# A change to a kernel

A Trainium2 kernel in Tile. Each change is traced through the code before it is run; then its result is given, and at the end why.

## The inputs

From the reference program:

~~~python
D_MODEL = 1024
BATCH = 1
SEQ = 512
DEPTH = 1
CHUNK = 64
Q_BLOCK = 128
HEAD_DIM = 64
H_DIFF = 4
H_FOX = 6
H_CHUNK = 6
N_PREV_CHUNKS = 8
REL_CLIP = 128
D_FF = 2816
CONV_WIDTH = 3
PLE_DIM = 256
EPS = 1e-6
NEG_INF = -1e30
W_DIFF = H_DIFF * HEAD_DIM
W_FOX = H_FOX * HEAD_DIM
W_CHUNK = H_CHUNK * HEAD_DIM
MIX_WIDTH = W_DIFF + W_FOX + W_CHUNK
IN_SIZES = (W_DIFF,) * 5 + (W_FOX,) * 3 + (H_FOX,) + (W_CHUNK,) * 3
IN_COLS = sum(IN_SIZES)
IN_SPLITS = tuple(int(c) for c in np.cumsum(IN_SIZES)[:-1])
ALIBI_SLOPES = tuple(2.0 ** (-8.0 * (h + 1) / H_DIFF) for h in range(H_DIFF))
kernel_name = "hymba_style_chunk_causal_hybrid_block"
_drawn_inputs = setup_inputs
def setup_inputs(seed: int = 0) -> dict:
    key = jax.random.key(seed)
    ks = jax.random.split(key, 20)
    f32 = jnp.float32
    nrm = lambda k, shape, s: jax.random.normal(k, shape, f32) * s
    gain = lambda k, shape: 1.0 + 0.05 * jax.random.normal(k, shape, f32)
    return {
        "x": jax.random.normal(ks[0], (BATCH, SEQ, D_MODEL), f32),
        "p": jax.random.normal(ks[1], (DEPTH, BATCH, SEQ, PLE_DIM), f32),
        "ln_mix": gain(ks[2], (DEPTH, D_MODEL)),
        "w_in": nrm(ks[3], (DEPTH, D_MODEL, IN_COLS), D_MODEL ** -0.5),
        "qk_gain": gain(ks[4], (DEPTH, 6, HEAD_DIM)),
        "lam_params": nrm(ks[5], (DEPTH, 4, HEAD_DIM), 0.1),
        "subln_gain": gain(ks[6], (DEPTH, HEAD_DIM)),
        "fgate_bias": jax.random.uniform(ks[7], (DEPTH, H_FOX), f32, 1.0, 4.0),
        "rel_bias": nrm(ks[8], (DEPTH, H_CHUNK, 2 * REL_CLIP + 1), 0.1),
        "w_out": nrm(ks[9], (DEPTH, MIX_WIDTH, D_MODEL), MIX_WIDTH ** -0.5),
        "ln_ffn": gain(ks[10], (DEPTH, D_MODEL)),
        "w_up": nrm(ks[11], (DEPTH, D_MODEL, 2 * D_FF), D_MODEL ** -0.5),
        "conv_w": nrm(ks[12], (DEPTH, CONV_WIDTH, 2 * D_FF), CONV_WIDTH ** -0.5),
        "conv_b": nrm(ks[13], (DEPTH, 2 * D_FF), 0.02),
        "w_down": nrm(ks[14], (DEPTH, D_FF, D_MODEL), D_FF ** -0.5),
        "ln_ple": gain(ks[15], (DEPTH, D_MODEL)),
        "w_ple_gate": nrm(ks[16], (DEPTH, D_MODEL, D_MODEL), D_MODEL ** -0.5),
        "w_ple_proj": nrm(ks[17], (DEPTH, PLE_DIM, D_MODEL), PLE_DIM ** -0.5),
    }
def setup_inputs(seed=0):
    import zlib
    import numpy as np
    out = dict(_drawn_inputs(seed))
    spreads = {}
    factors = {'subln_gain': 2.674, 'rel_bias': 8.0, 'conv_b': 4.475, 'ln_ple': 21.549}
    for name, (base, spread) in spreads.items():
        noise = np.random.default_rng([zlib.crc32(name.encode()), seed]).standard_normal(out[name].shape)
        drawn = base * np.exp(spread * noise) if base else spread * noise
        out[name] = __import__('jax').numpy.asarray(drawn.astype(out[name].dtype))
    for name, factor in factors.items():
        out[name] = (out[name] * factor).astype(out[name].dtype)
    return out
~~~

## The kernel

This version passes the check below.

~~~python
from contextlib import ExitStack
import concourse.bass as bass
import concourse.tile as tile
from concourse import mybir
from concourse.masks import make_identity
from concourse._compat import with_exitstack
F32 = mybir.dt.float32
F32R = mybir.dt.float32r
BF16 = mybir.dt.bfloat16
AF = mybir.ActivationFunctionType
ALU = mybir.AluOpType
AX = mybir.AxisListType
P = 128
D = 1024
S = 512
NT = S // P
KD = D // P
HD = 64
FF = 2816
NF = FF // P
PLE = 256
EPS = 1e-6
NEG = -1e30
CLIP = 128
NREL = 2 * CLIP + 1
LAM0 = 0.2
SLOPES = [2.0 ** (-8.0 * (h + 1) / 4) for h in range(4)]
IN_COLS = 3590
@with_exitstack
def kernel_body(ctx: ExitStack, tc: tile.TileContext, x, p, ln_mix, w_in, qk_gain,
                             lam_params, subln_gain, fgate_bias, rel_bias, w_out, ln_ffn, w_up,
                             conv_w, conv_b, w_down, ln_ple, w_ple_gate, w_ple_proj, out):
    nc = tc.nc
    x = x[0]
    p = p[0, 0]
    out = out[0]
    w_in, w_out, w_up, w_down = w_in[0], w_out[0], w_up[0], w_down[0]
    w_ple_gate, w_ple_proj = w_ple_gate[0], w_ple_proj[0]
    def f32(ap):
        return ap.bitcast(F32)
    cp = ctx.enter_context(tc.tile_pool(name="cp", bufs=1))
    dp = ctx.enter_context(tc.tile_pool(name="dp", bufs=1, space=bass.MemoryType.DRAM))
    ps = ctx.enter_context(tc.tile_pool(name="ps", bufs=1, space=bass.MemoryType.PSUM))
    class PE:
        pinned = False
        def matmul(self, *a, **k):
            ins = nc.tensor.matmul(*a, **k)
            if self.pinned:
                tc.keep_in_program_order(ins)
        def transpose(self, *a, **k):
            ins = nc.tensor.transpose(*a, **k)
            if self.pinned:
                tc.keep_in_program_order(ins)
    pe = PE()
    def bank(tag, name):
        return ps.tile([P, 512], F32, tag=tag, bufs={"z": 2, "s": 2, "t": 3, "o": 1}[tag], name=name)
    h = cp.tile([P, NT, D], F32, tag="h", name="h")
    Th = [cp.tile([P, 4, S], F32R, tag=f"Th{g}", name=f"Th{g}") for g in range(2)]
    Tl = [cp.tile([P, 4, S], F32R, tag=f"Tl{g}", name=f"Tl{g}") for g in range(2)]
    ident = cp.tile([P, P], F32, tag="ident", name="ident")
    make_identity(nc, ident)
    nhalf = cp.tile([P, 8], F32, tag="nhalf", name="nhalf")
    nc.vector.memset(nhalf, -0.5)
    onec = cp.tile([P, 1], F32, tag="onec", name="onec")
    nc.vector.memset(onec, 1.0)
    rstd = cp.tile([P, NT, 4], F32, tag="rstd", name="rstd")
    WARM = 6
    cols0 = cp.tile([P, 104], F32, tag="cols0", name="cols0")
    cols1 = cp.tile([P, 96], F32, tag="cols1", name="cols1")
    def load_gain(pool, tag, rtag, bufs, vec, name):
        g = pool.tile([P, D], F32, tag=tag, bufs=bufs, name=name)
        row = pool.tile([1, D], F32, tag=rtag, bufs=bufs, name=name + "_row")
        nc.sync.dma_start(out=row, in_=vec.unsqueeze(0))
        nc.gpsimd.partition_broadcast(g, row)
        return g
    pi = ctx.enter_context(tc.tile_pool(name="pi", bufs=1))
    W = {"pool": pi, "n": 768, "raw": 4, "hi": 8, "lo": 8}
    def load_w(src_fn, nk, m, n, name, eng=nc.vector, gain=None, later=False):
        wp, we = W["pool"], W["n"]
        raw = wp.tile([P, we], F32, tag="wraw", bufs=W["raw"], name=f"{name}_r")
        for dst, src in src_fn(raw):
            nc.sync.dma_start(out=dst, in_=src)
        hi = wp.tile([P, we], F32R, tag="whi", bufs=W["hi"], name=f"{name}_h")
        lo = wp.tile([P, we], F32R, tag="wlo", bufs=W["lo"], name=f"{name}_l")
        hv, lv = (t[:, : nk * n].rearrange("p (k c) -> p k c", k=nk) for t in (hi, lo))
        rv = raw[:, : nk * m].rearrange("p (k c) -> p k c", k=nk)
        if later:
            def split():
                nc.scalar.copy(hv[:, :, :m], rv)
                eng.tensor_tensor(out=lv[:, :, :m], in0=rv, in1=f32(hv[:, :, :m]), op=ALU.subtract)
                return hv, lv
            return split
        if gain is not None and eng is nc.gpsimd:
            for k in range(nk):
                eng.tensor_scalar(rv[:, k], rv[:, k], gain[:, k : k + 1], 1.0, ALU.mult, ALU.mult)
        if gain is None or eng is nc.gpsimd:
            nc.scalar.copy(hv[:, :, :m], rv)
            eng.tensor_tensor(out=lv[:, :, :m], in0=rv, in1=f32(hv[:, :, :m]), op=ALU.subtract)
        else:
            for k in range(nk):
                hk, lk, rk = (v[:, k, :m] for v in (hv, lv, rv))
                nc.scalar.activation(hk, rk, AF.Copy, scale=gain[:, k : k + 1])
                nc.vector.scalar_tensor_tensor(lk, rk, gain[:, k : k + 1], f32(hk), ALU.mult, ALU.subtract)
        return hv, lv
    def load_rect(w, k0, nk, c0, ncol, name, eng=nc.vector, gain=None):
        rows = w[k0 * P : (k0 + nk) * P, c0 : c0 + ncol].rearrange("(k p) c -> p k c", p=P)
        return load_w(lambda raw: [(raw[:, : nk * ncol].rearrange("p (k c) -> p k c", k=nk), rows)],
                      nk, ncol, ncol, name, eng, gain)
    def mm3(acc, ah, al, bh, bl, first, last):
        pe.matmul(acc, ah, bh, start=first, stop=False)
        pe.matmul(acc, ah, bl, start=False, stop=False)
        pe.matmul(acc, al, bh, start=False, stop=last)
    def token_stats(t, src, junk):
        r = rstd[:, t, :]
        nc.scalar.activation(junk, src, AF.Square, accum_out=r[:, 0:1])
        nc.gpsimd.tensor_scalar(r[:, 1:2], r[:, 0:1], 1.0 / D, EPS, ALU.mult, ALU.add)
        nc.gpsimd.tensor_tensor(out=r[:, 2:3], in0=r[:, 1:2], in1=nhalf[:, 0:1], op=ALU.pow)
        nc.gpsimd.tensor_scalar(r[:, 3:4], r[:, 2:3], r[:, 2:3], 1.0 / HD, ALU.mult, ALU.mult)
    def split_cols(src, t, g, name, gain=None):
        pt = bank("t", f"{name}_t{t}_{g}")
        for k in range(4):
            pe.transpose(pt[:, k * P : (k + 1) * P], src[:, k * P : (k + 1) * P], ident)
        v = pt.rearrange("p (k c) -> p k c", k=4)
        dh = Th[g][:, :, t * P : (t + 1) * P]
        dl = Tl[g][:, :, t * P : (t + 1) * P]
        if gain is None:
            nc.scalar.copy(dh, v)
            nc.vector.tensor_tensor(out=dl, in0=v, in1=f32(dh), op=ALU.subtract)
            return
        gk = [gain[:, 4 * g + k : 4 * g + k + 1] for k in range(4)]
        for k in range(4):
            nc.scalar.activation(dh[:, k], v[:, k], AF.Copy, scale=gk[k])
        for k in range(4):
            nc.vector.scalar_tensor_tensor(dl[:, k], v[:, k], gk[k], f32(dh[:, k]), ALU.mult, ALU.subtract)
    def tcol(T, k, t):
        return T[k // 4][:, k % 4, t * P : (t + 1) * P]
    p1 = tc.tile_pool(name="p1", bufs=1, side="right")
    ap = p1.__enter__()
    oall = ap.tile([P, 6, S], F32, tag="oall", name="oall")
    def in_w(c0, stride, ngrp, extra, name, pool_kk=()):
        n = ngrp * P + extra
        m = ngrp * P
        res = []
        for kk in range(KD // 2):
            def fn(raw, kk=kk):
                v = raw[:, : 2 * m].rearrange("p (k g c) -> p k g c", k=2, g=ngrp)
                return [(v[:, k], bass.AP(w_in.tensor, w_in.offset + (2 * kk + k) * P * IN_COLS + c0,
                                          [[IN_COLS, P], [stride, ngrp], [1, P]])) for k in range(2)]
            def load(later=False, kk=kk, fn=fn):
                if later:
                    return load_w(fn, 2, m, n, f"{name}_{kk}", nc.vector, None, True)
                hi, lo = load_w(fn, 2, m, n, f"{name}_{kk}", nc.gpsimd if kk in pool_kk else nc.vector)
                if extra:
                    src = wfg[:, 2 * kk : 2 * kk + 2, :]
                    nc.scalar.copy(hi[:, :, m:n], src)
                    nc.vector.tensor_tensor(out=lo[:, :, m:n], in0=src, in1=f32(hi[:, :, m:n]), op=ALU.subtract)
                return hi, lo
            res.append(load)
        return res, n
    def load_x(t, c=slice(0, D)):
        nc.sync.dma_start(out=h[:, t, c], in_=x[t * P : (t + 1) * P, c])
    gmix = cp.tile([P, KD], F32, tag="gmix", name="gmix")
    gmix_r = oall[0:KD, 2, NREL : NREL + P]
    nc.scalar.dma_start(out=gmix_r, in_=ln_mix[0].rearrange("(k p) -> k p", p=P))
    nc.scalar.preload_act_table_set("natural_log_exp_and_others")
    first_w, _ = in_w(0, 512, 3, 0, "A0")
    load_x(0, slice(0, S))
    first_w = [first_w[0](True), load_x(0, slice(S, D)), *(w(True) for w in first_w[1:])]
    del first_w[1]
    for t in range(1, NT):
        load_x(t)
    pe.pinned = True
    wm = bank("t", "warm")
    for _ in range(WARM):
        pe.transpose(wm[:, 0:P], ident, ident)
    pe.transpose(wm[:, P : P + KD], gmix_r, ident[0:KD, 0:KD])
    nc.scalar.copy(gmix, wm[:, P : P + KD])
    def first_norm(t):
        for g in range(2):
            split_cols(h[:, t, g * S : (g + 1) * S], t, g, "n1", gmix)
            yield
        token_stats(t, h[:, t, :], ap.tile([P, D], BF16, tag="e3", bufs=2, name=f"n1_sq{t}"))
    with tc.manual_schedule(engines={mybir.EngineType.Activation, mybir.EngineType.DVE}):
        n0 = first_norm(0)
        next(n0)
        ws0 = [first_w[0]()]
        for _ in range(WARM):
            pe.transpose(wm[:, 0:P], ident, ident)
        next(n0)
        ws0 += [w() for w in first_w[1:]]
        for _ in n0:
            pass
    first_w = ws0
    rows0 = ap.tile([P, P], F32, tag="e0", bufs=2, name="rows0")
    rows1 = ap.tile([P, P], F32, tag="e0", bufs=2, name="rows1")
    nc.vector.memset(rows0, 0.0)
    nc.vector.memset(rows1, 0.0)
    tc.keep_in_program_order(nc.gpsimd.dma_start(out=rows0[0:6, :].rearrange("r (j c) -> r j c", j=2),
                        in_=bass.AP(qk_gain.tensor, qk_gain.offset, [[HD, 6], [0, 2], [1, HD]])))
    tc.keep_in_program_order(nc.gpsimd.dma_start(out=rows0[6:7, :].rearrange("r (j c) -> r j c", j=2),
                        in_=bass.AP(subln_gain.tensor, subln_gain.offset, [[HD, 1], [0, 2], [1, HD]])))
    tc.keep_in_program_order(nc.gpsimd.dma_start(out=rows0[8:96, :], in_=conv_w[0, 0:2].rearrange("w (f p) -> (w f) p", p=P)))
    tc.keep_in_program_order(nc.gpsimd.dma_start(out=rows0[96:104, :], in_=ln_ple[0].rearrange("(k p) -> k p", p=P)))
    tc.keep_in_program_order(nc.gpsimd.dma_start(out=rows1[8:52, :], in_=conv_w[0, 2].rearrange("(f p) -> f p", p=P)))
    tc.keep_in_program_order(nc.gpsimd.dma_start(out=rows1[52:96, :], in_=conv_b[0].rearrange("(f p) -> f p", p=P)))
    fgb = ap.tile([P, 6], F32, tag="fgb", name="fgb")
    tc.keep_in_program_order(nc.gpsimd.dma_start(out=fgb, in_=bass.AP(fgate_bias.tensor, fgate_bias.offset, [[0, P], [1, 6]])))
    lam_t = ap.tile([P, 4, HD], F32, tag="e1", bufs=2, name="lam_t")
    tc.keep_in_program_order(nc.gpsimd.dma_start(out=lam_t, in_=bass.AP(lam_params.tensor, lam_params.offset, [[0, P], [HD, 4], [1, HD]])))
    relt = oall[0:6, 2, 0:NREL]
    tc.keep_in_program_order(nc.gpsimd.dma_start(out=relt, in_=rel_bias[0]))
    gq = cp.tile([P, 8], F32, tag="gq", name="gq")
    def columns():
        pc = bank("t", "pc")
        pe.transpose(pc[:, 0:P], rows0, ident)
        pe.transpose(pc[:, P : 2 * P], rows1, ident)
        nc.vector.tensor_copy(cols0, pc[:, 0:104])
        nc.vector.tensor_copy(cols1, pc[:, P : P + 96])
        nc.gpsimd.tensor_scalar(gq[:, 0:6], cols0[:, 0:6], HD ** -0.5, 1.0, ALU.mult, ALU.mult)
        nc.gpsimd.tensor_scalar(gq[:, 6:7], cols0[:, 6:7], 1.0 - LAM0, 1.0, ALU.mult, ALU.mult)
        yield
    lam_p = ap.tile([P, 2, HD], F32, tag="e0", bufs=2, name="lam_p")
    nc.vector.tensor_tensor(out=lam_p[:, 0, :], in0=lam_t[:, 0, :], in1=lam_t[:, 1, :], op=ALU.mult)
    nc.vector.tensor_tensor(out=lam_p[:, 1, :], in0=lam_t[:, 2, :], in1=lam_t[:, 3, :], op=ALU.mult)
    lam_s = ap.tile([P, 4], F32, tag="lams", name="lam_s")
    nc.vector.tensor_reduce(out=lam_s[:, 0:2], in_=lam_p, axis=AX.X, op=ALU.add)
    nc.scalar.activation(lam_s[:, 2:4], lam_s[:, 0:2], AF.Exp)
    nlam = ap.tile([P, 1], F32, tag="nlam", name="nlam")
    nc.vector.tensor_tensor(out=nlam, in0=lam_s[:, 3:4], in1=lam_s[:, 2:3], op=ALU.subtract)
    nc.gpsimd.tensor_scalar(nlam, nlam, -LAM0, 1.0, ALU.add, ALU.mult)
    EU = 640
    rel_x = dp.tile([6, P, 640], F32, tag="rel_x", name="rel_x")
    def rel_tables():
        ec = ap.tile([6, EU - NREL], F32, tag="e2", bufs=2, name="ec")
        nc.vector.memset(ec, 0.0)
        nc.vector.tensor_scalar(ec, ec, relt[:, NREL - 1 : NREL], 1.0, ALU.add, ALU.mult)
        er = ap.tile([6, NREL], F32, tag="e2", bufs=2, name="er")
        rev = bass.AP(relt.tensor, relt.offset + NREL - 1, [relt.ap[0], [-1, NREL]])
        nc.vector.tensor_copy(er, rev)
        rel_d = dp.tile([6, EU], F32, tag="rel_d", name="rel_d")
        tc.keep_in_program_order(nc.scalar.dma_start(out=rel_d[:, : EU - NREL], in_=ec))
        tc.keep_in_program_order(nc.scalar.dma_start(out=rel_d[:, EU - NREL :], in_=er))
        tc.keep_in_program_order(nc.scalar.dma_start(out=rel_x, in_=bass.AP(rel_d.tensor, rel_d.offset, [[EU, 6], [0, P], [1, EU]])))
        yield
    dist = oall[:, 5, :]
    tc.keep_in_program_order(
        nc.gpsimd.iota(dist, [[-1, S]], base=384, channel_multiplier=1, allow_small_or_imprecise_dtypes=True))
    nc.vector.scalar_tensor_tensor(dist, dist, -1.0, dist, ALU.mult, ALU.max)
    bones = oall[:, 4, 0:P]
    nc.gpsimd.memset(bones, 0.0)
    nc.gpsimd.memset(bones[0:HD, 0:HD], 1.0)
    nc.gpsimd.memset(bones[HD:P, HD:P], 1.0)
    wfg = ap.tile([P, KD, 6], F32, tag="wfg", name="wfg")
    tc.keep_in_program_order(nc.gpsimd.dma_start(out=wfg, in_=w_in[:, 2432:2438].rearrange("(k p) c -> p k c", p=P)))
    fg = oall[:, 3, :].rearrange("p (t c) -> p t c", t=NT)
    nc.vector.memset(fg, 0.0)
    def qk_zn(z, zn, t, name):
        sq = ap.tile([P, 2 * P], F32, tag="sq", bufs=1, name=f"{name}_sq{t}")
        nc.scalar.activation(sq, z[:, 0 : 2 * P], AF.Square)
        rs = ap.tile([P, 8], F32, tag="rs", bufs=3, name=f"{name}_rs{t}")
        nc.vector.tensor_reduce(out=rs[:, 0:4], in_=sq.rearrange("p (g c) -> p g c", c=HD), axis=AX.X, op=ALU.add)
        nc.gpsimd.tensor_scalar(rs[:, 0:4], rs[:, 0:4], rstd[:, t, 3:4], EPS, ALU.mult, ALU.add)
        nc.gpsimd.tensor_tensor(out=rs[:, 4:8], in0=rs[:, 0:4], in1=nhalf[:, 0:4], op=ALU.pow)
        nc.vector.scalar_tensor_tensor(zn[:, t, :].rearrange("p (g c) -> p g c", c=HD),
                                       z[:, 0 : 2 * P].rearrange("p (g c) -> p g c", c=HD), rstd[:, t, 2:3],
                                       rs[:, 4:8].unsqueeze(2).broadcast_to([P, 4, HD]), ALU.mult, ALU.mult)
    def feature_cols(zn, j, name):
        pt = bank("t", f"{name}_p")
        for t in range(NT):
            pe.transpose(pt[:, t * P : (t + 1) * P], zn[:, t, j * P : (j + 1) * P], ident)
        return pt
    UP, DN = slice(0, HD), slice(HD, P)
    HALF = (UP, DN)
    KL = [[ap.tile([P, S], F32R, tag=f"kl{b}{i}", name=f"kl{b}{i}") for i in range(2)] for b in range(2)]
    KL_FREE = list(KL)
    def key_zeros():
        for b in range(2):
            for i in range(2):
                c = HALF[1 - i]
                tc.keep_in_program_order(nc.gpsimd.tensor_scalar(
                    KL[b][i][c, :], onec[c, :].broadcast_to([HD, S]), 0.0, 1.0, ALU.mult, ALU.mult))
        yield
    def move(dst, src):
        nc.gpsimd.tensor_scalar(dst, f32(src), 1.0, 1.0, ALU.mult, ALU.mult)
    def split_q(zn, g, name):
        pt = feature_cols(zn, 0, name)
        q0, q1 = (ap.tile([P, S], F32R, tag="q", bufs=4, name=f"{name}_q{i}") for i in range(2))
        lo = ap.tile([P, S], F32R, tag="ql", bufs=1, name=f"{name}_ql")
        nc.scalar.activation(q0, pt, AF.Identity, scale=g)
        nc.vector.scalar_tensor_tensor(lo, pt, g, f32(q0), ALU.mult, ALU.subtract)
        move(q1[DN], q0[DN])
        move(q0[DN], lo[UP])
        move(q1[UP], lo[DN])
        return q0, q1
    def split_k(zn, g, name):
        pt = feature_cols(zn, 1, name)
        k0, k1 = (ap.tile([P, S], F32R, tag="k", bufs=4, name=f"{name}_k{i}") for i in range(2))
        kl = KL_FREE.pop(0)
        nc.scalar.activation(k0, pt, AF.Identity, scale=g)
        for hh in range(2):
            c = HALF[hh]
            nc.vector.scalar_tensor_tensor(kl[hh][c, :], pt[c, :], g[c, :], f32(k0[c, :]), ALU.mult, ALU.subtract)
        move(k1[DN], k0[DN])
        move(k1[UP], k0[DN])
        move(k0[DN], k0[UP])
        return (k0, k1), kl
    GAIN = {"A": 0, "B": 2, "C": 4}
    V, QK, ZN = {}, {}, {}
    def project(ws, n, t, z, evac, prefetch):
        for k in range(KD):
            wh, wl = ws[k // 2]
            mm3(z[:, :n], tcol(Th, k, t), tcol(Tl, k, t), wh[:, k % 2, :], wl[:, k % 2, :], k == 0, k == KD - 1)
            if k < KD - 1:
                yield
        evac()
        for w in prefetch:
            w()
        yield
    def in_unit(pr, part, n, t, ws, prefetch):
        name = f"{pr}{'b' if part else ''}"
        if t == 0:
            ZN[pr, part] = ap.tile([P, NT, 2 * P], F32, tag="zn", bufs=2, name=f"{name}_zn")
            if part == 0:
                V[pr] = ap.tile([P, NT, 2 * P], F32R, tag="V", bufs=3, name=f"{pr}_V")
        z = bank("s" if pr == "A0" and t % 2 else "z", f"{name}_z{t}")
        def evac():
            if part == 0:
                v = V[pr]
                vh = bass.AP(v.tensor, v[:, t, :].offset, [v.ap[0], [192, 2], [1, HD]])
                zv = z[:, 2 * P : 3 * P].rearrange("p (g c) -> p g c", c=HD)
                nc.scalar.activation(vh, zv, AF.Copy, scale=rstd[:, t, 2:3])
                nc.vector.scalar_tensor_tensor(v[:, t, HD : HD + P].rearrange("p (g c) -> p g c", c=HD), zv,
                                               rstd[:, t, 2:3], f32(vh), ALU.mult, ALU.subtract)
            elif n > 2 * P:
                nc.vector.scalar_tensor_tensor(fg[:, t, 0:6], z[:, 2 * P : 2 * P + 6], rstd[:, t, 2:3], fgb,
                                               ALU.mult, ALU.add)
            qk_zn(z, ZN[pr, part], t, name)
        return project(ws, n, t, z, evac, prefetch)
    def qk_cols(pr, part):
        g = GAIN[pr[0]]
        zn = ZN[pr, part]
        q = split_q(zn, gq[:, g : g + 1], f"{pr}_q{part}")
        yield
        QK[pr, part] = (q, *split_k(zn, cols0[:, g + 1 : g + 2], f"{pr}_k{part}"))
        yield
    fk_d = dp.tile([6, S], F32, tag="fk_d", name="fk_d")
    fq = ap.tile([P, NT, 8], F32, tag="fq", name="fq")
    def forget_cumsum():
        xv = fg[:, :, 0:6]
        fa = ap.tile([P, NT, 6], F32, tag="fa", name="fa")
        nc.vector.scalar_tensor_tensor(fa, xv, -1.0, xv, ALU.mult, ALU.max)
        nc.scalar.activation(fa, fa, AF.Exp, scale=-1.0)
        nc.scalar.activation(fa, fa, AF.Ln, bias=onec)
        nc.vector.scalar_tensor_tensor(xv, xv, 0.0, fa, ALU.min, ALU.subtract)
        yield
        pf = bank("t", "pf")
        for t in range(NT):
            pe.transpose(pf[:, t * P : (t + 1) * P], fg[:, t, :], ident)
        fs = ap.tile([P, S], F32, tag="bias", bufs=3, name="fs")
        ones = ap.tile([P, S], F32, tag="bias", bufs=3, name="f_ones")
        nc.gpsimd.memset(ones, 1.0)
        nc.vector.tensor_tensor_scan(fs, ones, pf, 0.0, ALU.mult, ALU.add)
        nf = ap.tile([6, S], F32, tag="bias", bufs=3, name="nf")
        nc.vector.tensor_scalar(nf, fs[0:6, :], -1.0, 1.0, ALU.mult, ALU.mult)
        nc.sync.dma_start(out=fk_d, in_=nf)
        yield
        pq = bank("t", "pq")
        for t in range(NT):
            pe.transpose(pq[:, t * P : (t + 1) * P], fs[:, t * P : (t + 1) * P], ident)
        nc.vector.tensor_copy(fq[:, :, 0:6], pq.rearrange("p (t c) -> p t c", t=NT)[:, :, 0:6])
        yield
    ptc = [ap.tile([P, S], F32R, tag=f"ptc{b}", name=f"ptc{b}") for b in range(2)]
    for b in range(2):
        nc.scalar.activation(ptc[b][:, 0:P], ident, AF.Copy, scale=0.0)
    def head_bias(kind, hd):
        tb = ap.tile([P, S], F32, tag="bias", bufs=3, name=f"bias_{kind}{hd}")
        if kind == "A":
            nc.gpsimd.tensor_scalar(tb, dist, -SLOPES[hd], 1.0, ALU.mult, ALU.mult)
        elif kind == "C":
            src = bass.AP(rel_x.tensor, rel_x[hd].offset + P - 1, [[EU - 1, P], [1, S]])
            nc.sync.dma_start(out=tb, in_=src)
        else:
            nc.sync.dma_start(out=tb, in_=bass.AP(fk_d.tensor, fk_d[hd : hd + 1, :].offset, [[0, P], [1, S]]))
        if kind != "B":
            nc.gpsimd.memset(tb[0:HD, S - HD : S], NEG)
            return lambda qb: [(0, tb[:, S - (qb + 1) * P : S])]
        dg = ap.tile([P, S], F32, tag="fbias", bufs=2, name=f"dg_{hd}")
        nc.gpsimd.affine_select(dg.rearrange("p (b c) -> p b c", b=NT), tb.rearrange("p (b c) -> p b c", b=NT),
                                pattern=[[0, NT], [-1, P]], compare_op=ALU.is_ge, fill=NEG, base=0,
                                channel_multiplier=1)
        return lambda qb: ([(0, tb[:, : qb * P])] if qb else []) + [(qb * P, dg[:, qb * P : (qb + 1) * P])]
    def softmax_map(m, hh, qb, bias, rowb, name):
        L = (qb + 1) * P
        N = max(L, 256)
        q, k, kl = m[0][hh], m[1][hh], m[2]
        c = slice(qb * P, L)
        sp = bank("s", f"{name}_s")
        pe.matmul(sp[:, :N], q[:, c], k[:, :N], start=True, stop=False)
        pe.matmul(sp[:, :N], q[:, c], kl[hh][:, :N], start=False, stop=True)
        e = ap.tile([P, L], F32, tag=f"e{qb}", bufs=2, name=f"{name}_e")
        st = ap.tile([P, 4], F32, tag="st", bufs=12, name=f"{name}_st")
        init = 3.0e38
        for n, (c0, tab) in enumerate(bias):
            c = slice(c0, c0 + tab.shape[1])
            acc = st[:, 3 * n : 3 * n + 1]
            nc.vector.tensor_tensor_reduce(out=e[:, c], in0=sp[:, c], in1=tab, scale=-1.0, scalar=init,
                                           op0=ALU.add, op1=ALU.min, accum_out=acc)
            init = acc
        if rowb is not None:
            nc.vector.scalar_tensor_tensor(st[:, 0:1], init, rowb, rowb, ALU.subtract, ALU.add)
            init = st[:, 0:1]
        nc.scalar.activation(e, e, AF.Exp, scale=-1.0, bias=init, accum_out=st[:, 1:2])
        nc.vector.reciprocal(st[:, 2:3], st[:, 1:2])
        return e, st
    BIAS, PROB, PT, O, PTC_OF = {}, {}, {}, {}, []
    def scores(pr, hh, qbs):
        kind, i = pr[0], int(pr[1])
        hd = 2 * i + hh
        if (pr, hh) not in BIAS:
            BIAS[pr, hh] = head_bias(kind, hd)
            PROB[pr, hh] = []
        for qb in qbs:
            bq = BIAS[pr, hh](qb)
            rowb = fq[:, qb, hd : hd + 1] if kind == "B" else None
            e, st = softmax_map(QK[pr, 0], hh, qb, bq, rowb, f"{pr}_{hh}_{qb}")
            if kind == "A":
                yield
                e2, st2 = softmax_map(QK[pr, 1], hh, qb, bq, rowb, f"{pr}_{hh}_{qb}b")
                nc.gpsimd.tensor_scalar(e2, e2, st2[:, 2:3], nlam, ALU.mult, ALU.mult)
                nc.vector.scalar_tensor_tensor(e, e, st[:, 2:3], e2, ALU.mult, ALU.add)
            else:
                nc.gpsimd.tensor_scalar(e, e, st[:, 2:3], 1.0, ALU.mult, ALU.mult)
            PROB[pr, hh].append(e)
            if hh == 1 and qb == NT - 1:
                KL_FREE.extend(QK[pr, part][2] for part in range(2) if (pr, part) in QK)
            yield
    def prob_cols(pr, hh):
        probs = PROB[pr, hh]
        tiles = []
        for kb in range(2):
            n = (NT - kb) * P
            pt = bank("t", f"{pr}_{hh}_pt{kb}")
            for qb in range(kb, NT):
                pe.transpose(pt[:, (qb - kb) * P : (qb - kb + 1) * P], probs[qb][:, kb * P : (kb + 1) * P], ident)
            th = ap.tile([P, S], F32R, tag="pth", bufs=3, name=f"{pr}_{hh}_pth{kb}")
            tl = ap.tile([P, S], F32R, tag="ptl", bufs=3, name=f"{pr}_{hh}_ptl{kb}")
            nc.scalar.copy(th[:, :n], pt[:, :n])
            nc.vector.tensor_tensor(out=tl[:, :n], in0=pt[:, :n], in1=f32(th[:, :n]), op=ALU.subtract)
            tiles.append((th[:, :n], tl[:, :n]))
            yield
        assert not PTC_OF
        PTC_OF.append((pr, hh))
        pt = bank("t", f"{pr}_{hh}_ptc")
        pe.transpose(pt[:, P : 2 * P], probs[3][:, 3 * P : 4 * P], ident)
        pe.transpose(pt[:, 2 * P : 3 * P], probs[2][:, 2 * P : 3 * P], ident)
        pe.transpose(pt[:, 3 * P : 4 * P], probs[3][:, 2 * P : 3 * P], ident)
        th, tl = ptc
        nc.scalar.copy(th[:, P:], pt[:, P:])
        nc.vector.tensor_tensor(out=tl[:, P:], in0=pt[:, P:], in1=f32(th[:, P:]), op=ALU.subtract)
        tiles.append((th[:, 2 * P :], tl[:, 2 * P :]))
        tiles.append((th[:, : 2 * P], tl[:, : 2 * P]))
        PT[pr, hh] = tiles
        yield
    def values(pr, hh):
        if hh == 0:
            O[pr] = oall[:, pairs.index(pr) % 6, :]
        base = hh * HD
        po = bank("o", f"{pr}_{hh}_po")
        for kb in range(NT):
            off = min(kb, 2) * P
            v = V[pr][:, kb, hh * P : (hh + 1) * P]
            for j in range(2):
                pe.matmul(po[:, off:], v, PT[pr, hh][kb][j], start=kb == 0 and j == 0, stop=kb == 3 and j == 1)
            if kb % 2 == 1 and kb < 3:
                yield
        PTC_OF.remove((pr, hh))
        other = HD - base
        tmp = ap.tile([P, S], F32, tag="otmp", bufs=1, name=f"{pr}_{hh}_ot")
        nc.scalar.copy(tmp[base : base + HD, :], po[other : other + HD, :])
        nc.vector.tensor_tensor(out=O[pr][base : base + HD, :], in0=po[base : base + HD, :],
                                in1=tmp[base : base + HD, :], op=ALU.add)
        yield
    def subln(pr):
        o = O[pr]
        sq = ap.tile([P, S], F32, tag="otmp", bufs=1, name=f"{pr}_osq")
        nc.scalar.activation(sq, o, AF.Square)
        pm = bank("o", f"{pr}_pm")
        pe.matmul(pm, bones, sq, start=True, stop=True)
        mt = ap.tile([P, S], F32, tag="fbias", bufs=2, name=f"{pr}_mt")
        nc.vector.tensor_scalar(mt, pm, 1.0 / HD, EPS, ALU.mult, ALU.add)
        y = ap.tile([P, S], F32, tag="fbias", bufs=2, name=f"{pr}_y")
        nc.scalar.activation(y, mt, AF.Ln)
        nc.scalar.activation(y, y, AF.Exp, scale=-0.5)
        nc.vector.tensor_tensor(out=sq, in0=y, in1=y, op=ALU.mult)
        nc.vector.scalar_tensor_tensor(sq, sq, -0.5, mt, ALU.mult, ALU.mult)
        nc.vector.scalar_tensor_tensor(y, sq, 1.5, y, ALU.add, ALU.mult)
        nc.vector.scalar_tensor_tensor(o, o, gq[:, 6:7], y, ALU.mult, ALU.mult)
        yield
    def split_o(k0, k1, c, eng=nc.vector):
        g, ks = k0 // 4, slice(k0 % 4, (k1 - 1) % 4 + 1)
        o = oall[:, k0 % 6 : (k1 - 1) % 6 + 1, c]
        nc.scalar.copy(Th[g][:, ks, c], o)
        eng.tensor_tensor(out=Tl[g][:, ks, c], in0=o, in1=f32(Th[g][:, ks, c]), op=ALU.subtract)
    def out_unit(n, t, ks, wts, prefetch):
        acc = bank("s" if n and ks[0] else "z", f"wo_{ks[0]}_{n}_{t}")
        for k in ks:
            mm3(acc, tcol(Th, k, t), tcol(Tl, k, t), wts[k][0][:, 0], wts[k][1][:, 0], k == ks[0], k == ks[-1])
            if k != ks[-1]:
                yield
        hv = h[:, t, n * S : (n + 1) * S]
        nc.vector.tensor_tensor(out=hv, in0=hv, in1=acc, op=ALU.add)
        for w in prefetch:
            w()
        yield
    pairs = ["A0", "A1", "B0", "B1", "B2", "C0", "C1", "C2"]
    parts = []
    for i in range(2):
        parts.append((f"A{i}", 0, i * P, 512, 3, 0))
        parts.append((f"A{i}", 1, 256 + i * P, 512, 2, 6 if i == 0 else 0))
    for i in range(3):
        parts.append((f"B{i}", 0, 1280 + i * P, 384, 3, 0))
    for i in range(3):
        parts.append((f"C{i}", 0, 2438 + i * P, 384, 3, 0))
    steps = {}
    def at(slot, gen, *args, start=1):
        steps.setdefault(slot, []).append((start, gen, args))
    def run(fill, todo):
        todo = [(start, gen(*args)) for start, gen, args in todo]
        for j in range(8):
            next(fill, None)
            while todo and j >= todo[0][0]:
                try:
                    next(todo[0][1])
                    break
                except StopIteration:
                    todo.pop(0)
        for _ in fill:
            pass
        for _, g in todo:
            for _ in g:
                pass
    T = {
        "n1": (0, 6), "n2": (0, 7), "n3": (2, 2), "col": (4, 1), "kz": (3, 5), "A0a": (6, 2), "A0b": (9, 0), "fc": (9, 2),
        "A1a": (15, 0), "A1b": (17, 3), "rel": (11, 0), "A0s01": (10, 1), "A0s02": (11, 1), "A0p0": (12, 5), "A0s11": (12, 5),
        "A0v0": (14, 6), "A0s12": (14, 1), "A0p1": (15, 4), "A0v1": (16, 3), "A0n": (17, 0), "A1s01": (18, 3), "A1s02": (18, 7),
        "A1p0": (20, 6), "A1s11": (20, 7), "A1v0": (21, 7), "A1s12": (21, 4), "A1p1": (23, 3), "A1v1": (24, 2), "A1n": (27, 2),
        "B0a": (22, 0), "B0s0": (24, 1), "B0s1": (24, 0), "B0p0": (25, 1), "B0v0": (26, 0), "B0p1": (26, 1), "B0v1": (27, 1),
        "B1a": (24, 4), "B1s0": (25, 4), "B1s1": (26, 3), "B1p0": (27, 1), "B1v0": (28, 1), "B1p1": (28, 3), "B1v1": (29, 1),
        "B2a": (28, 7), "B2s0": (29, 1), "B2s1": (30, 1), "B2p0": (31, 2), "B2v0": (32, 1), "B2p1": (32, 1), "B2v1": (33, 1),
        "C0a": (32, 5), "C0s0": (33, 5), "C0s1": (34, 4), "C0p0": (34, 4), "C0v0": (35, 7), "C0p1": (36, 1), "C0v1": (36, 6),
        "C1a": (36, 3), "C1s0": (37, 5), "C1s1": (38, 4), "C1p0": (38, 6), "C1v0": (40, 1), "C1p1": (40, 2), "C1v1": (41, 1),
        "C2a": (40, 5), "C2s0": (41, 2), "C2s1": (42, 1), "C2p0": (43, 1), "C2v0": (44, 1), "C2p1": (44, 2), "C2v1": (45, 4),
        "wA0b": (0, 0), "wA1a": (1, 0), "wA1b": (1, 0), "wB0a": (1, 0), "wB1a": (0, 0), "wB2a": (1, 0), "wC0a": (2, 0),
        "wC1a": (0, 0), "wC2a": (0, 0),
    }
    def add(key, gen, *args):
        at(T[key][0], gen, *args, start=T[key][1])
    POOL_KK = ((), (3,), (1, 3), (1, 2, 3), range(4))
    for t in range(1, NT):
        add(f"n{t}", first_norm, t)
    add("col", columns)
    add("kz", key_zeros)
    add("A0a", qk_cols, "A0", 0)
    add("A0b", qk_cols, "A0", 1)
    add("fc", forget_cumsum)
    add("A1a", qk_cols, "A1", 0)
    add("A1b", qk_cols, "A1", 1)
    add("rel", rel_tables)
    for pr in ("A0", "A1"):
        add(pr + "s01", scores, pr, 0, (0, 1))
        add(pr + "s02", scores, pr, 0, (2, 3))
        add(pr + "p0", prob_cols, pr, 0)
        add(pr + "v0", values, pr, 0)
        add(pr + "s11", scores, pr, 1, (0, 1))
        add(pr + "s12", scores, pr, 1, (2, 3))
        add(pr + "p1", prob_cols, pr, 1)
        add(pr + "v1", values, pr, 1)
        add(pr + "n", subln, pr)
    for pr in ("B0", "B1", "B2", "C0", "C1", "C2"):
        add(pr + "v1", values, pr, 1)
    for pr in ("B0", "B1", "B2", "C0", "C1", "C2"):
        add(pr + "a", qk_cols, pr, 0)
        add(pr + "s0", scores, pr, 0, range(NT))
        add(pr + "s1", scores, pr, 1, range(NT))
        add(pr + "p0", prob_cols, pr, 0)
        add(pr + "v0", values, pr, 0)
        add(pr + "p1", prob_cols, pr, 1)
    for k in steps:
        steps[k].sort(key=lambda x: x[0])
    pe.pinned = True
    wo = {}
    def WO(k, n):
        return nc.gpsimd if n == 1 or k >= 6 else nc.vector
    def wo_load(k, n):
        def load():
            wo[k, n] = load_rect(w_out, k, 1, n * S, S, f"wo{k}_{n}", WO(k, n))
        return load
    slot = 0
    ws = first_w
    for j, (pr, part, c0, stride, ngrp, extra) in enumerate(parts):
        n = ngrp * P + extra
        nxt = []
        if j + 1 < len(parts):
            q = parts[j + 1]
            loads, _ = in_w(q[2], q[3], q[4], q[5], f"{q[0]}{'b' if q[1] else ''}", POOL_KK[T["w" + q[0] + "ab"[q[1]]][0]])
            pre = [[lambda f=f: nxt.append(f())] for f in loads]
        else:
            pre = [[wo_load(k, 0) for k in ks] for ks in ((0, 1), (2, 3), (4,), (5,))]
        for t in range(NT):
            run(in_unit(pr, part, n, t, ws, pre[t]), steps.get(slot, []))
            slot += 1
            if slot >= 37:
                c = slice((slot - 37) * P, (slot - 36) * P)
                split_o(0, 4, c)
                if slot < 40:
                    split_o(4, 5, c)
        ws = nxt
    split_o(4, 5, slice(3 * P, S))
    split_o(5, 6, slice(0, S))
    for n in range(2):
        for t in range(NT):
            wts = {k: wo[k, n] for k in range(6)}
            pre = []
            if n == 0:
                pre = [wo_load(k, 1) for k in ((0, 1), (2, 3), (4,), (5,))[t]]
            else:
                pre = [wo_load(6 + t // 2, t % 2)]
            if slot == T["C1v1"][0] + 1:
                split_o(6, 7, slice(0, S))
            run(out_unit(n, t, range(6), wts, pre), steps.get(slot, []))
            slot += 1
    split_o(7, 8, slice(0, S))
    def last_out(t):
        for n in range(2):
            for _ in out_unit(n, t, (6, 7), {k: wo[k, n] for k in (6, 7)}, []):
                pass
    p1.__exit__(None, None, None)
    mp = ctx.enter_context(tc.tile_pool(name="mp", bufs=1, side="right", reuse_waits="tile"))
    def mtmp(dt, m, name):
        return mp.tile([P, S * m], dt, tag="conv", bufs=6, name=name)
    pproj = mp.tile([P, NT, D], F32, tag="pproj", name="pproj")
    g_ffn = load_gain(mp, "gain", "gainrow", 1, ln_ffn[0], "g_ffn")
    HN = {}
    def ffn_norm(t):
        token_stats(t, h[:, t, :], mtmp(BF16, 2, f"n2_sq{t}"))
        HN[t] = []
        for g in range(2):
            c = slice(g * S, (g + 1) * S)
            hn = mtmp(F32, 1, f"n2_hn{t}_{g}")
            nc.vector.scalar_tensor_tensor(hn, h[:, t, c], rstd[:, t, 2:3], g_ffn[:, c], ALU.mult, ALU.mult)
            HN[t].append(hn)
    def ffn_cols(t):
        for g in range(2):
            split_cols(HN[t][g], t, g, "n2")
    pT, WPP = [], {}
    def ple_cols():
        pin = mp.tile([P, NT, PLE], F32, tag="pin", name="pin")
        nc.sync.dma_start(out=pin, in_=p.rearrange("(t p) c -> p t c", p=P))
        for k in range(2):
            pt = bank("t", f"pT{k}")
            for t in range(NT):
                pe.transpose(pt[:, t * P : (t + 1) * P], pin[:, t, k * P : (k + 1) * P], ident)
            th = mp.tile([P, S], F32R, tag=f"pTh{k}", name=f"pTh{k}")
            tl = mp.tile([P, S], F32R, tag=f"pTl{k}", name=f"pTl{k}")
            nc.scalar.copy(th, pt)
            nc.vector.tensor_tensor(out=tl, in0=pt, in1=f32(th), op=ALU.subtract)
            pT.append((th, tl))
    def ple_load(n):
        WPP[n] = [load_rect(w_ple_proj, k, 1, n * S, S, f"wpp{k}_{n}", nc.gpsimd) for k in range(2)]
    def ple_unit(n, t):
        acc = bank("zs"[t % 2], f"pp_{n}_{t}")
        for k in range(2):
            a, b = (o[:, t * P : (t + 1) * P] for o in pT[k])
            mm3(acc, a, b, WPP[n][k][0][:, 0], WPP[n][k][1][:, 0], k == 0, k == 1)
        nc.scalar.copy(pproj[:, t, n * S : (n + 1) * S], acc)
    U, UW = {}, {}
    def load_up(f):
        eng = nc.gpsimd if f == 0 else nc.vector
        w6 = [load_rect(w_up, 0, 6, c * P, P, f"wu{c}", eng) for c in (f, NF + f)]
        def fn(raw):
            v = raw[:, : 4 * P].rearrange("p (g k c) -> p g k c", g=2, k=2)
            return [(v[:, g], w_up[6 * P : 8 * P, c * P : (c + 1) * P].rearrange("(k p) c -> p k c", p=P))
                    for g, c in enumerate((f, NF + f))]
        w2 = load_w(fn, 4, P, P, f"wu{f}_2")
        for g, c in enumerate((f, NF + f)):
            UW[c] = [tuple(w[:, k] for w in w6[g]) for k in range(6)] + [tuple(w[:, 2 * g + k] for w in w2) for k in range(2)]
    def up_part(f, c):
        if f not in UW:
            load_up(f)
        if f not in U:
            U[f] = bank("z" if f < NF else "s", f"u{f}")
        for k in range(KD):
            hi, lo = UW[f][k]
            mm3(U[f][:, c], hi, lo, Th[k // 4][:, k % 4, c], Tl[k // 4][:, k % 4, c], k == 0, k == KD - 1)
    def conv(f):
        u = U[f]
        c = mp.tile([P, S], F32, tag="conv", bufs=6, name=f"c{f}")
        nc.scalar.activation(c, u, AF.Identity, scale=cols1[:, 8 + f : 9 + f], bias=cols1[:, 52 + f : 53 + f])
        nc.vector.scalar_tensor_tensor(c[:, 1:], u[:, : S - 1], cols0[:, 52 + f : 53 + f], c[:, 1:], ALU.mult, ALU.add)
        nc.vector.scalar_tensor_tensor(c[:, 2:], u[:, : S - 2], cols0[:, 8 + f : 9 + f], c[:, 2:], ALU.mult, ALU.add)
        return c
    def ff_half(fs, a, n=2):
        c = slice(a * S // n, (a + 1) * S // n)
        for f in fs:
            up_part(f, c)
            yield
            up_part(NF + f, c)
            yield
    def ff_act(f):
        cg, cv = conv(f), conv(NF + f)
        nc.scalar.activation(cg, cg, AF.Silu)
        nc.vector.tensor_tensor(out=cg, in0=cg, in1=cv, op=ALU.mult)
        gh = mp.tile([P, S], F32R, tag="gh", bufs=12, name=f"gh{f}")
        gl = mp.tile([P, S], F32R, tag="gl", bufs=12, name=f"gl{f}")
        nc.scalar.copy(gh, cg)
        nc.vector.tensor_tensor(out=gl, in0=cg, in1=f32(gh), op=ALU.subtract)
        gT[f] = (gh, gl)
    def down(fs, n, after=None):
        tail = len(fs) - 4
        accs = [bank("t" if t < 3 else "o", f"dn_{fs[0]}_{n}_{t}") for t in range(NT)]
        wts = []
        def mm(i, t):
            a, b = (g[:, t * P : (t + 1) * P] for g in gT[fs[i]])
            mm3(accs[t], a, b, *wts[i], i == 0, i == len(fs) - 1)
        for i in range(0, len(fs), 2):
            for j in range(2):
                hi, lo = load_rect(w_down, fs[i + j], 1, n * S, S, f"wd{fs[i + j]}_{n}")
                wts.append((hi[:, 0], lo[:, 0]))
                for t in range(NT if i < tail else 0):
                    mm(i + j, t)
        for t in range(NT):
            for i in range(tail, len(fs)):
                mm(i, t)
            hv = h[:, t, n * S : (n + 1) * S]
            nc.vector.tensor_tensor(out=hv, in0=hv, in1=accs[t], op=ALU.add)
            if after is not None:
                after(t)
    gT = {}
    ple_cols()
    ple_load(0)
    last_out(0)
    ffn_norm(0)
    last_out(1)
    ffn_norm(1)
    last_out(2)
    ffn_norm(2)
    ffn_cols(0)
    last_out(3)
    ffn_norm(3)
    ffn_cols(1)
    for t in range(NT):
        ple_unit(0, t)
    for j, _ in enumerate(ff_half((0, 1), 0)):
        if j in (0, 2):
            ffn_cols(2 + j // 2)
    for _ in ff_half((0, 1), 1):
        pass
    pe.pinned = False
    for f in (0, 1):
        ff_act(f)
    ple_load(1)
    for t in range(NT):
        ple_unit(1, t)
    for f in range(2, 12):
        for _ in ff_half((f,), 0, 1):
            pass
        ff_act(f)
    for n in range(2):
        down(list(range(12)), n)
    for f in range(12, NF):
        for _ in ff_half((f,), 0, 1):
            pass
        ff_act(f)
    down(list(range(12, NF)), 0)
    def ple_norm(t):
        token_stats(t, h[:, t, :], mtmp(BF16, 2, f"n3_sq{t}"))
    def after(t):
        ple_norm(t)
        if t > 0:
            split_cols(h[:, t - 1, S:], t - 1, 1, "n3")
    for t in range(NT):
        split_cols(h[:, t, 0:S], t, 0, "n3")
    WG = []
    def gate_load(n):
        WG.append([])
        for k in range(KD):
            hi, lo = load_rect(w_ple_gate, k, 1, n * S, S, f"wg{k}_{n}", gain=cols0[:, 96 + k : 97 + k])
            WG[n].append((hi[:, 0], lo[:, 0]))
    down(list(range(12, NF)), 1, after)
    for n in range(2):
        gate_load(n)
        for t in range(NT):
            acc = bank("z", f"pg_{n}_{t}")
            for k in range(KD):
                mm3(acc, tcol(Th, k, t), tcol(Tl, k, t), *WG[n][k], k == 0, k == KD - 1)
            if n == 0 and t == 0:
                split_cols(h[:, 3, S:], 3, 1, "n3")
            y = mp.tile([P, S], F32, tag="conv", bufs=6, name=f"y{n}_{t}")
            c = slice(n * S, (n + 1) * S)
            nc.scalar.activation(y, acc, AF.Sigmoid, scale=rstd[:, t, 2:3])
            nc.vector.tensor_tensor(out=y, in0=y, in1=pproj[:, t, c], op=ALU.mult)
            nc.vector.tensor_tensor(out=y, in0=y, in1=h[:, t, c], op=ALU.add)
            nc.sync.dma_start(out=out[t * P : (t + 1) * P, c], in_=y)
_INS = ['x', 'p', 'ln_mix', 'w_in', 'qk_gain', 'lam_params', 'subln_gain', 'fgate_bias', 'rel_bias',
        'w_out', 'ln_ffn', 'w_up', 'conv_w', 'conv_b', 'w_down', 'ln_ple', 'w_ple_gate', 'w_ple_proj']
_OUTS = [((1, 512, 1024), 'float32')]
def kernel(**inputs):
    import numpy as _np
    import concourse.bacc as _bacc
    import concourse.tile as _tile
    from concourse import mybir as _mybir
    from concourse.bass_utils import run_bass_kernel_spmd as _run
    nc = _bacc.Bacc("TRN2", target_bir_lowering=False, num_devices=1)
    arrays, args = {}, []
    for name in _INS:
        a = _np.ascontiguousarray(inputs[name])
        arrays[f"in_{name}_dram"] = a
        args.append(nc.dram_tensor(f"in_{name}_dram", a.shape, _mybir.dt.from_np(a.dtype), kind="ExternalInput").ap())
    for i, (shape, dtype) in enumerate(_OUTS):
        dt = _mybir.dt.from_np(_np.dtype(dtype))
        args.append(nc.dram_tensor(f"out_{i}_dram", shape, dt, kind="ExternalOutput").ap())
    with _tile.TileContext(nc, schedule_with_timeline_sim=True) as tc:
        kernel_body(tc, *args)
    r = _run(nc, [arrays], core_ids=[0])
    got = tuple(r.results[0][f"out_{i}_dram"] for i in range(len(_OUTS)))
    return got[0]
~~~

## The check

Each version is built for the chip and then run in the instruction-level simulator with its race detector on. The run must end, and the outputs must be finite and agree with the reference within bounds. A version can fail by a data race, a semaphore race, a deadlock, NaN or inf, wrong values, a read of memory that it has not written, or a refusal by the build. The simulator fills memory that was never written with NaN and refuses most reads of bytes that still belong to an earlier tile. Tile gives a tile its slot at its first write; tiles of one tag take their slots in the order in which the code first writes them, while other ready work may be reordered; a deadlock over slots is found when the kernel is built.

## Change 1, to the kernel above

~~~diff
--- before.py
+++ after.py
@@ -175,21 +175,31 @@
         pe.transpose(wm[:, 0:P], ident, ident)
     pe.transpose(wm[:, P : P + KD], gmix_r, ident[0:KD, 0:KD])
     nc.scalar.copy(gmix, wm[:, P : P + KD])
+    UP, DN = slice(0, HD), slice(HD, P)
+    HALF = (UP, DN)
+    KL = [[ap.tile([P, S], F32R, tag=f"kl{b}{i}", name=f"kl{b}{i}") for i in range(2)] for b in range(2)]
+    KL_FREE = list(KL)
+    for b in range(2):
+        for i in range(2):
+            c = HALF[1 - i]
+            tc.keep_in_program_order(nc.gpsimd.tensor_scalar(
+                KL[b][i][c, :], onec[c, :].broadcast_to([HD, S]), 0.0, 1.0, ALU.mult, ALU.mult))
     def first_norm(t):
         for g in range(2):
             split_cols(h[:, t, g * S : (g + 1) * S], t, g, "n1", gmix)
             yield
         token_stats(t, h[:, t, :], ap.tile([P, D], BF16, tag="e3", bufs=2, name=f"n1_sq{t}"))
-    with tc.manual_schedule(engines={mybir.EngineType.Activation, mybir.EngineType.DVE}):
-        n0 = first_norm(0)
-        next(n0)
-        ws0 = [first_w[0]()]
-        for _ in range(WARM):
-            pe.transpose(wm[:, 0:P], ident, ident)
-        next(n0)
-        ws0 += [w() for w in first_w[1:]]
-        for _ in n0:
-            pass
+    given = tc.manual_schedule(engines={mybir.EngineType.Activation, mybir.EngineType.DVE})
+    given.__enter__()
+    n0 = first_norm(0)
+    next(n0)
+    ws0 = [first_w[0]()]
+    for _ in range(WARM):
+        pe.transpose(wm[:, 0:P], ident, ident)
+    next(n0)
+    ws0 += [w() for w in first_w[1:]]
+    for _ in n0:
+        pass
     first_w = ws0
     rows0 = ap.tile([P, P], F32, tag="e0", bufs=2, name="rows0")
     rows1 = ap.tile([P, P], F32, tag="e0", bufs=2, name="rows1")
@@ -259,7 +269,7 @@
         nc.scalar.activation(sq, z[:, 0 : 2 * P], AF.Square)
         rs = ap.tile([P, 8], F32, tag="rs", bufs=3, name=f"{name}_rs{t}")
         nc.vector.tensor_reduce(out=rs[:, 0:4], in_=sq.rearrange("p (g c) -> p g c", c=HD), axis=AX.X, op=ALU.add)
-        nc.gpsimd.tensor_scalar(rs[:, 0:4], rs[:, 0:4], rstd[:, t, 3:4], EPS, ALU.mult, ALU.add)
+        nc.vector.tensor_scalar(rs[:, 0:4], rs[:, 0:4], rstd[:, t, 3:4], EPS, ALU.mult, ALU.add)
         nc.gpsimd.tensor_tensor(out=rs[:, 4:8], in0=rs[:, 0:4], in1=nhalf[:, 0:4], op=ALU.pow)
         nc.vector.scalar_tensor_tensor(zn[:, t, :].rearrange("p (g c) -> p g c", c=HD),
                                        z[:, 0 : 2 * P].rearrange("p (g c) -> p g c", c=HD), rstd[:, t, 2:3],
@@ -269,17 +279,6 @@
         for t in range(NT):
             pe.transpose(pt[:, t * P : (t + 1) * P], zn[:, t, j * P : (j + 1) * P], ident)
         return pt
-    UP, DN = slice(0, HD), slice(HD, P)
-    HALF = (UP, DN)
-    KL = [[ap.tile([P, S], F32R, tag=f"kl{b}{i}", name=f"kl{b}{i}") for i in range(2)] for b in range(2)]
-    KL_FREE = list(KL)
-    def key_zeros():
-        for b in range(2):
-            for i in range(2):
-                c = HALF[1 - i]
-                tc.keep_in_program_order(nc.gpsimd.tensor_scalar(
-                    KL[b][i][c, :], onec[c, :].broadcast_to([HD, S]), 0.0, 1.0, ALU.mult, ALU.mult))
-        yield
     def move(dst, src):
         nc.gpsimd.tensor_scalar(dst, f32(src), 1.0, 1.0, ALU.mult, ALU.mult)
     def split_q(zn, g, name):
@@ -540,7 +539,7 @@
             for _ in g:
                 pass
     T = {
-        "n1": (0, 6), "n2": (0, 7), "n3": (2, 2), "col": (4, 1), "kz": (3, 5), "A0a": (6, 2), "A0b": (9, 0), "fc": (9, 2),
+        "n1": (0, 6), "n2": (0, 7), "n3": (2, 2), "col": (4, 1), "A0a": (6, 2), "A0b": (9, 0), "fc": (9, 2),
         "A1a": (15, 0), "A1b": (17, 3), "rel": (11, 0), "A0s01": (10, 1), "A0s02": (11, 1), "A0p0": (12, 5), "A0s11": (12, 5),
         "A0v0": (14, 6), "A0s12": (14, 1), "A0p1": (15, 4), "A0v1": (16, 3), "A0n": (17, 0), "A1s01": (18, 3), "A1s02": (18, 7),
         "A1p0": (20, 6), "A1s11": (20, 7), "A1v0": (21, 7), "A1s12": (21, 4), "A1p1": (23, 3), "A1v1": (24, 2), "A1n": (27, 2),
@@ -559,7 +558,6 @@
     for t in range(1, NT):
         add(f"n{t}", first_norm, t)
     add("col", columns)
-    add("kz", key_zeros)
     add("A0a", qk_cols, "A0", 0)
     add("A0b", qk_cols, "A0", 1)
     add("fc", forget_cumsum)
@@ -609,6 +607,8 @@
         for t in range(NT):
             run(in_unit(pr, part, n, t, ws, pre[t]), steps.get(slot, []))
             slot += 1
+            if slot == 5:
+                given.__exit__(None, None, None)
             if slot >= 37:
                 c = slice((slot - 37) * P, (slot - 36) * P)
                 split_o(0, 4, c)
~~~

### Trace

1. The hunks, in order.
   - Hunk 1a: `UP`, `DN`, `HALF`, `KL`, `KL_FREE` and the four Pool zero writes move up, before `first_norm`. They touch tags `kl00` to `kl11`, each [128, 512] F32R, bufs 1.
   - Hunk 1b: the `with tc.manual_schedule(engines={Activation, DVE})` block becomes `given.__enter__()`, with no exit there.
   - Hunk 2: in `qk_zn`, the scaling of `rs[:, 0:4]` goes from Pool to DVE.
   - Hunk 3: the old `KL` definitions and `key_zeros` are removed.
   - Hunks 4 and 5: the `"kz"` entry and its `add` go.
   - Hunk 6: `given.__exit__(None, None, None)` runs when `slot == 5`.

2. Moved `KL` zeros. Is everything they read written by then? `onec` gets `nc.vector.memset(onec, 1.0)` near the top, before the manual region. `HD`, `S`, `P` and `ap` exist. Each zero write covers 64 partitions × 512 columns: `KL[b][0]` on 64:128 and `KL[b][1]` on 0:64. `split_k` later writes `kl[hh][HALF[hh]]`, the complementary half, so all 128 partitions are written before `softmax_map` reads them. The tags have one tile each, so no slot wait arises. All operands are in SBUF, which Pool may use. These bytes are covered.

3. Removed `key_zeros`. `T["kz"]` was used only through `add("kz", key_zeros)`, and both are gone. The other names (`HALF`, `KL_FREE`, `DN`) are defined earlier in the same function, so the closures in `split_q` and `split_k` still find them.

4. Hunk 2. `nc.vector.tensor_scalar(rs[:, 0:4], rs[:, 0:4], rstd[:, t, 3:4], EPS, ALU.mult, ALU.add)` has one SBUF tensor input, one [128, 1] pointer scalar and one immediate. The Trainium skill's Vector engine page allows such a scalar operand. It follows the DVE reduce that writes `rs[:, 0:4]`, a same-engine read after write that needs a semaphore. Tile tracks RAW dependencies and generates all semaphores. `rstd[:, t, 3:4]` comes from `token_stats(t)`, which is written earlier for each t. The operand forms are legal.

5. What does the longer region hold? From `given.__enter__()` to the end of slot 4, ACT and DVE instructions keep the order in which the code writes them. The body of `manual_schedule` is not printed; its name, its engine set and its earlier use around interleaved ACT and DVE work show a fixed order for those two queues. Newly inside on DVE, in order:
   - the two `memset`s of `rows0` and `rows1`;
   - two `tensor_tensor` into `lam_p`;
   - the reduce into `lam_s`, the `nlam` subtract, `dist`, and the `fg` memset;
   - the DVE work of slots 0 to 4.

6. A fixed order is harmless unless a tile's first write waits for an accessor that comes later. Go through the tags. `e1` has only `lam_t` here, against bufs 2. `e3` holds `n1_sq0` to `n1_sq3`, each written and finished within one ACT instruction. `rs` has bufs 3, and its users finish in order. Tag `e0` has bufs 2 and three tiles: `rows0`, `rows1`, `lam_p`.

7. Who releases an `e0` slot? `rows0` takes the first slot and `rows1` the second at their `memset`s. `lam_p` is first written by `nc.vector.tensor_tensor(out=lam_p[:, 0, :], ...)` and must wait until `rows0` is released, after all accessors of `rows0`. The last accessor is in `columns`: `pe.transpose(pc[:, 0:P], rows0, ident)`. The schedule says `"col": (4, 1)`, so this comes in slot 4 after two steps of that slot's projection. In the code it is after `lam_p`, by more than four slots.

8. Can PE reach that transpose while DVE stands at `lam_p`? `pe.pinned = True` was set before the region, and every PE instruction goes through `tc.keep_in_program_order(ins)`. So the transposes in `columns` come after all PE work of slots 0 to 3. Hand run:
   - Slot 0, A0 t=0: reads `Th`/`Tl` columns 0:128 and the first weights, all written before `lam_p`. `z` takes a bank of tag `z`. PE can run these matmuls.
   - From j=6 and j=7 and the flush after, `first_norm(1)` and then `first_norm(2)` call `split_cols`. PE transposes fill a `t` bank, ACT copies to `dh`, and DVE writes `dl` with `nc.vector.scalar_tensor_tensor(dl[:, k], ...)`.
   - Those `dl` writes come after `lam_p` on DVE, so with DVE held they do not issue. Their `t` banks stay in use; tag `t` has bufs 3, so the four new banks of t=1 and t=2 cannot all be had.
   - Slot 1, A0 t=1: the third matmul in `mm3` reads `tcol(Tl, k, 1)`, columns 128:256, which only the held DVE instructions write. PE stops here at the latest.

9. Would a slot come free by another route? `rows1` in the other slot is read by `pe.transpose(pc[:, P : 2 * P], rows1, ident)`, right behind the transpose of `rows0`, so it is no earlier. The DMAs into both tiles are on Pool and only add accessors. Does any PE work in slots 0 to 3 avoid DVE? Even apart from the slot 1 operand, slot 4's first matmul takes the third `z` tile, with bufs 2 (A0 t=0 and t=2 use `z`, t=1 and t=3 use `s`); the first `z` tile needs DVE's zn multiply in `qk_zn`. So several edges lead from the `columns` transpose back to DVE work behind `lam_p`.

10. In the version before, the region ended after `first_norm(0)`. `lam_p` was then outside the fixed order, so DVE work of slots 0 to 3 could pass it, PE could reach `columns`, and `lam_p` could take its slot afterwards. That freedom is what the change removes for these instructions.

11. The cycle is: `lam_p` write on DVE → release of `rows0` → transpose in `columns` on PE → slot 1 matmuls on PE → `Tl` for t=1 on DVE → `lam_p` write on DVE. Every edge is printed, apart from the order that the region imposes.

12. Remaining places. ACT's `Exp` on `lam_s` and `nc.scalar.activation(ptc[b][:, 0:P], ...)` are in the fixed order too; the `Exp` waits for DVE's `lam_s`, so ACT also stops before slot 0's evacuation. This tightens the same cycle. The exit at `slot == 5` comes after slot 4's flush, so `columns` and everything in the cycle lie inside the region. No data race or unwritten read was found.

13. Weighing: the moved zeros and the DVE scaling hold up. The slot cycle on tag `e0` is certain wherever DVE follows the written order, and it would be met when the kernel is built, before any value is computed. The forecast is a deadlock over slots.

Verdict before the run: it deadlocks (chance of passing: 6 in 100).

### Result

The version deadlocked.

~~~text
DeadlockException: Deadlock detected!
Tile A1_0_r_527 (needed by I-528, InstDMACopy from kernel.py::82) is waiting for a slot of tag 'wraw' of pool 'pi' (bufs=4); all of that tag's slots are held by A0b_0_r_268, A0b_1_r_360, A0b_2_r_434, A0b_3_r_477.
Tile n1_t2_1_308 (needed by I-309, InstMatmult from kernel.py::51) is waiting for a slot of tag 't' of pool 'ps' (bufs=3); all of that tag's slots are held by n1_t1_0_243, n1_t1_1_277, n1_t2_0_295.
Tile lam_p_195 (needed by I-196, InstTensorTensor from kernel.py::233) is waiting for a slot of tag 'e0' of pool 'p1' (bufs=2); all of that tag's slots are held by rows0_179, rows1_180.
If the tiles on a line above must be live at the same time, raise bufs= for their tag or give some of them another tag.
  line 822, in kernel: with _tile.TileContext(nc, schedule_with_timeline_sim=True) as tc:
~~~

## Trying a fix

Steps 7 to 11 found this: `lam_p_195` waits for tag `e0`, bufs=2, held by `rows0_179` and `rows1_180`. The `t` and `wraw` lines follow from held DVE. The repair takes `lam_p` off `e0`; tag `e1` holds only `lam_t` until scoring, so its second slot is free.

~~~diff
--- before.py
+++ after.py
@@ -230,5 +230,5 @@
         nc.gpsimd.tensor_scalar(gq[:, 6:7], cols0[:, 6:7], 1.0 - LAM0, 1.0, ALU.mult, ALU.mult)
         yield
-    lam_p = ap.tile([P, 2, HD], F32, tag="e0", bufs=2, name="lam_p")
+    lam_p = ap.tile([P, 2, HD], F32, tag="e1", bufs=2, name="lam_p")
     nc.vector.tensor_tensor(out=lam_p[:, 0, :], in0=lam_t[:, 0, :], in1=lam_t[:, 1, :], op=ALU.mult)
     nc.vector.tensor_tensor(out=lam_p[:, 1, :], in0=lam_t[:, 2, :], in1=lam_t[:, 3, :], op=ALU.mult)
~~~

`lam_p` takes the free `e1` slot beside `lam_t`, so DVE reaches the `dl` writes and PE reaches `columns`. Its 512 bytes per partition fit the tag's 1024, so the space total is unchanged. The next `e1` tiles come in slot 10, long after the lambda reduce. In the remaining tags of the region, each evicted tile has its last accessor earlier in the code. A fault hidden by the build failure remains the main risk. Chance of passing: 88 in 100.

The patched version passed the check.

The run confirms that freeing `lam_p` from tag `e0` ends the deadlock, with slot 4 still inside the region; the patched version was not run on a chip. The patch cures the fault and gives up no part of the change. No added order shows beyond `lam_p` sharing the slots of `e1`. The moved `KL` zeros and the DVE scaling passed with it, though no run tested either alone. No other place to mend shows.

## Why change 1 failed

The rule that decides the case: a tile gets its slot at its first write, as the check states, and waits there while other tiles hold all slots of its tag, as the message shows. In a fixed engine order, everything behind that write waits too. That `manual_schedule` fixes this order is inferred from its name and use. Before the change, the region closed after `first_norm(0)`, so DVE work could pass the `lam_p` write.

On a chip. The build stops while the instructions are being ordered, so no program exists and nothing reaches a chip.

The trace in hindsight. The forecast of a deadlock over slots was right. Steps 7 and 8 decided it, and both hold: three `e0` tiles on 2 slots, four `t` banks on 3, and two `next(fill)` calls before `columns`. The cycle in step 11 closes through the slot 1 matmuls, while the message shows PE stopping sooner, in slot 0; step 8's "PE stops here at the latest" allows that. Steps 5 and 10 rested on the unprinted body of `manual_schedule`; the runs support that reading. Step 11's "Every edge is printed" passes over one more: the PE order rests on `tc.keep_in_program_order`, whose body is not printed either. The patched version keeps the exit at `slot == 5` and passes, so the length of the region was harmful only through the `e0` slots.

To carry over. When a fixed-order region over some engines is widened, list each tile first written inside it whose tag is already full, and check that every access to the tile that holds the slot it needs can finish without any work placed behind that write.
